# A change to a kernel

A Trainium2 kernel in raw Bass. Each change is traced through the code before it is run; then its result is given, and at the end why.

## The inputs

From the reference program:

~~~python
D_MODEL = 1024
BATCH = 1
SEQ = 512
DEPTH = 2
DEC_BATCH = 8
DEC_SEQ = 4
PAST_LEN = 256
PAGE_SIZE = 128
N_AB = (DEPTH + 1) // 2
N_C = DEPTH // 2
D_A = D_MODEL // 2
H_B = 8
HEAD_DIM = (D_MODEL // 2) // H_B
D_B = H_B * HEAD_DIM
CONV_WIDTH = 31
D_IN_AB = 2 * D_A + 3 * D_B + H_B
D_MIX_AB = D_A + D_B
D_C = D_MODEL
H_C = 8
C_HD = D_C // H_C
CHUNK = 128
Q_BLOCK = 128
D_FF = 4 * D_MODEL
POOL_NUM = 5
POOL_DEN = 4
FORGET_BIAS_MEAN = 3.0
RMS_EPS = 1e-6
LN_EPS = 1e-5
ATTN_SCALE = HEAD_DIM ** -0.5
kernel_name = 'hybrid_conformer_fox_chunkmlp_step'
~~~

The reference program's inputs, by name, type and shape:

~~~text
x_prompt: float32 [1, 512, 1024]
x_sample: float32 [8, 4, 1024]
cache_k: float32 [1, 20, 128, 8, 64]
cache_v: float32 [1, 20, 128, 8, 64]
cache_logf: float32 [1, 20, 128, 8]
state_conv: float32 [1, 8, 30, 512]
page_table: int32 [8, 2]
norm_mix_g: float32 [2, 1024]
norm_ffn_g: float32 [2, 1024]
w_in_ab: float32 [1, 1024, 2568]
b_forget: float32 [1, 8]
q_norm_g: float32 [1, 64]
k_norm_g: float32 [1, 64]
conv_w: float32 [1, 31, 512]
conv_b: float32 [1, 512]
conv_ln_g: float32 [1, 512]
conv_ln_b: float32 [1, 512]
w_out_ab: float32 [1, 1024, 1024]
w_in_c: float32 [1, 1024, 2048]
sgu_ln_g: float32 [1, 1024]
sgu_ln_b: float32 [1, 1024]
w_spatial: float32 [1, 8, 128, 128]
b_spatial: float32 [1, 8, 128]
w_out_c: float32 [1, 1024, 1024]
w_ff_up: float32 [2, 1024, 4096]
w_ff_down: float32 [2, 4096, 1024]
~~~

## The kernel

This version passes the check below. Parts that the changes do not touch are left out, as marked.

~~~python
from contextlib import ExitStack
import concourse.bass as bass
from concourse import mybir
F32 = mybir.dt.float32
F32R = mybir.dt.float32r
BF16 = mybir.dt.bfloat16
I32 = mybir.dt.int32
# ... lines 8 to 14 stand in the diff
RMS_EPS = 1e-6
LN_EPS = 1e-5
INPUTS = ["x_prompt", "x_sample", "cache_k", "cache_v", "cache_logf", "state_conv", "page_table",
# ... lines 18 to 20 left out
def output_shapes(a):
    batch, seq, d = a["x_prompt"]
    nb, nq, _ = a["x_sample"]
    nab, _, _, heads, hd = a["cache_k"]
# ... lines 25 to 35 left out
        self.engine, self.sem, self.count = engine, sem, 0
# ... lines 37 to 40 left out
def build(nc, i, o):
    D = i["x_prompt"].shape[2]
    S = i["x_prompt"].shape[1]
    NB, NQ, _ = i["x_sample"].shape
    H, HD = i["cache_k"].shape[3:]
    PAGE = i["cache_k"].shape[2]
    PAGES = i["page_table"].shape[1]
    TAPS = i["conv_w"].shape[1]
    HIST = TAPS - 1
    DA = i["conv_w"].shape[2]
    FF = i["w_ff_up"].shape[2]
    NS = NB * NQ
    T = NS + S
    HALF = T // 2
    KT = D // P
    CT = DA // P
    QT = S // P
    TT = QT + 1
    CHUNKS = FF // D
    PAIRS = H // 2
    HQ = H * NQ
    NEWC = PAGES * PAGE
    KS = NEWC + NS
    assert (D, S, NS, H, HD, PAGE, PAGES) == (1024, 512, 32, 8, 64, 128, 2) and HQ == 32
    def tok(t):
        return (0, NS) if t == 0 else (NS + P * (t - 1), NS + P * t)
# ... lines 67 to 71 left out
    with ExitStack() as ctx:
        def sem(name):
            return ctx.enter_context(nc.semaphore(name))
        where = [nc.sbuf_base + (-nc.sbuf_base) % 64]
        def at(name, shape, dt, offset):
            return nc.alloc_sbuf_tensor_at(name, shape, dt, offset=offset)
# ... lines 78 to 82 left out
        def sb(name, shape, dt):
            n = 2 if dt == BF16 else 4
            for s in shape[1:]:
                n *= s
            return at(name, shape, dt, room(n))
        TB = T * 4
        xT = sb("xT", [P, KT, T], F32)
# ... lines 90 to 93 left out
        r_all = sb("r_all", [P, T], F32)
        zone_sq = room(3 * TB)
        zone_t = room(4 * TB)
        ident = sb("ident", [P, P], F32)
        tri = sb("tri", [P, P], F32)
        ones = sb("ones", [P, P], F32)
# ... lines 100 to 114 stand in the diff
        glu_new = sb("glu_new", [P, CT, NS], F32)
        zone_e = where[0]
        A_hi, A_lo = at("A_hi", [P, KT, T], F32R, reg1), at("A_lo", [P, KT, T], F32R, reg1 + KT * TB)
# ... lines 118 to 122 left out
        st_nat = at("st_nat", [P, 2, DA], F32, reg2 + TT * D * 4)
        rows = at("rows", [60, P], F32, reg2 + TT * D * 4 + 2 * DA * 4)
        cw_nat = at("cw_nat", [TAPS, DA], F32, reg2 + TT * D * 4 + 2 * DA * 4 + 512)
# ... lines 126 to 129 left out
        ssq = at("ssq", [P, T], F32, zone_sq)
        sq = at("sq", [P, 2, T], F32, zone_sq + TB)
# ... lines 132 to 139 left out
        zone_kT = where[0]
        kT = sb("kT", [P, H, T], F32)
        v_nat = sb("v_nat", [P, TT, H * HD], F32)
# ... lines 143 to 146 left out
        nat_buf = sb("nat_buf", [P, 3, 4, HD + 2], F32)
        zone_pt = where[0]
        lf_pg = at("lf_pg", [P, PAGES, NB, H], F32, spare)
# ... lines 150 to 155 stand in the diff
        self_q = at("self_q", [H * NB, 2, P], F32, reg1 + 5760)
        assert 6784 <= CT * TB
        kc_T = [at(f"kc_T{s}", [P, PAIRS, NEWC], F32, zone_glu + 4096 * s) for s in range(2)]
        v_pg = [at(f"v_pg{b}", [P, PAGES, H * HD], F32, (zone_kT if b < 4 else reg2) + (b % 4) * 2 * TB)
# ... lines 160 to 165 stand in the diff
        pt_sb = at("pt_sb", [1, NB * PAGES], I32, zone_pt + 8192 - 64 - 1536)
        assert zone_pt + 6656 <= nc.sbuf_usable_end
# ... lines 168 to 179 left out
        V_MIX, V_FFN, V_CB, V_CG, V_CL, V_SG, V_SB = [0, 8], [16, 24], 32, 36, 40, 44, 52
        ps = ctx.enter_context(nc.psum_tensor("ps", [P, 8, 512], F32))
        def result(s):
            return ps[:, 2 * s:2 * s + 2, 0:HALF]
        def glu_window(c):
            rows_ = glu_s[:, c, :, :]
            return bass.AP(rows_.tensor, rows_.offset, [list(rows_.ap[0]), [HIST + NQ, NB], [1, NQ], [1, TAPS]])
        def two(ap):
            return ap.rearrange("p (s c) -> p s c", s=2)
        raw_in = [sem(f"raw_in{s}") for s in range(2)]
        hi_done, lo_done, tile_done, evac_done = sem("hi_done"), sem("lo_done"), sem("tile_done"), sem("evac_done")
# ... lines 191 to 194 left out
        xh_done, xl_done, sq_done, ssq_done = sem("xh_done"), sem("xl_done"), sem("sq_done"), sem("ssq_done")
        stat_done, sqrt_done, r_done = sem("stat_done"), sem("sqrt_done"), sem("r_done")
        ah_done, al_done, cyh_done = sem("ah_done"), sem("al_done"), sem("cyh_done")
        consts, vec_in, vec_T, vec_ok = sem("consts"), sem("vec_in"), sem("vec_T"), sem("vec_ok")
        st_in, st_T, bc_in, wfg_in, wfg_ok = sem("st_in"), sem("st_T"), sem("bc_in"), sem("wfg_in"), sem("wfg_ok")
        x_in = [sem(f"x_in{g}") for g in range(4)]
        xc_done, prod_done, psum_red, bd_zero, prep_done, silu_done = (sem("xc_done"), sem("prod_done"), sem("psum_red"),
# ... lines 202 to 208 stand in the diff
        s_done, max_done, exp_done, p_ready, pT_done, pT_evac = (sem("s_done"), sem("max_done"), sem("exp_done"),
                                                                sem("p_ready"), sem("pT_done"), sem("pT_evac"))
        pv_done, mh_done, ml_done = sem("pv_done"), sem("mh_done"), sem("ml_done")
        pt_in, lf_in = sem("pt_in"), sem("lf_in")
        kpg_in = [sem(f"kpg_in{s}") for s in range(2)]
        vpg_in = [sem(f"vpg_in{b}") for b in range(NB)]
        kcT_done, kcT_evac, sc_done = sem("kcT_done"), sem("kcT_evac"), sem("sc_done")
# ... lines 216 to 221 stand in the diff
                                                    sem("w4_ok"), sem("bs_in"))
        g_done, vn_T, vn_ok, mix_done, mix_ok = sem("g_done"), sem("vn_T"), sem("vn_ok"), sem("mix_done"), sem("mix_ok")
# ... lines 224 to 228 left out
        w_in = i["w_in_ab"][0].rearrange("(k p) n -> p k n", p=P)
# ... lines 230 to 234 left out
        def _(sp):
            def load(b, even, lo, hi):
                if not (isinstance(b, int) and b < 2):
                    sp.wait_ge(lo_done, 2 * b - 2)
                for dst, src in (lo, hi):
                    sp.dma_start(w_raw[:, even, dst[0]:dst[1], dst[2]:dst[3]], src).then_inc(raw_in[even], 16)
            def by_rows(w, c0):
                return [((4 * s, 4 * s + 4, 0, 256), w[:, 4 * s:4 * s + 4, c0:c0 + 256]) for s in range(2)]
            for g in range(4):
                c0, c1 = 256 * g, 256 * g + 256
# ... lines 245 to 252 stand in the diff
            n_pool = i["cache_k"].shape[1]
            page = [sp.value_load(pt_sb[0:1, s:s + 1], min_val=0, max_val=n_pool - 1) for s in range(NB * PAGES)]
            lf_rows = i["cache_logf"][0].rearrange("n k h -> (n k) h")
            sp.wait_ge(st_T, 1)
            for b in range(NB):
                for g in range(PAGES):
                    sp.dma_start(lf_pg[:, g, b, :],
                                 lf_rows[bass.ds(page[PAGES * b + g] * PAGE, PAGE), :]).then_inc(lf_in, 16)
# ... lines 261 to 266 left out
            def gather(cache, slot, b, arrived):
                src = cache[0].rearrange("n k h d -> (n k) (h d)")
                for g in range(PAGES):
                    sp.dma_start(slot[:, g, :], src[bass.ds(page[PAGES * b + g] * PAGE, PAGE), :]).then_inc(arrived, 16)
# ... lines 271 to 309 left out
            for g, (c0, c1) in enumerate(((0, 512), (512, 768), (768, 1024))):
                sp.wait_ge(y_ok, c1 // P)
                sp.dma_start(o["y_prompt"][0].rearrange("(t p) d -> p t d", p=P)[:, :, c0:c1],
                             y_nat[:, 1:TT, c0:c1]).then_inc(stored, 16)
                sp.dma_start(o["y_sample"].rearrange("b q d -> (b q) d")[:, c0:c1],
                             y_nat[0:NS, 0, c0:c1]).then_inc(stored, 16)
            sp.wait_ge(stored, 6 * 16)
        @block.gpsimd
        def _(pool):
# ... lines 319 to 323 left out
            link = Chain(pool, pool_seq)
            def mask(ap, pattern, op, base, mult, fill):
                link(pool.affine_select(out=ap, in_=ap, compare_op=op, fill=fill, base=base,
                                        pattern=pattern, channel_multiplier=mult))
            link(pool.memset(ident[:, :], 0.0))
            mask(ident[:, :], [[-1, P]], ALU.not_equal, 0, 1, 1.0)
# ... lines 330 to 336 stand in the diff
            link(pool.memset(ident_b[:, :], 0.0))
            mask(ident_b[:, :], [[-1, P]], ALU.not_equal, 0, 1, 1.0)
            link(pool.memset(mask_b[:, :], 0.0))
            mask(mask_b[:, :], [[-1, P]], ALU.is_ge, 0, 1, NEG)
            link(pool.memset(maskT_b[:, :, :], 0.0))
            for g in range(2):
                m4 = maskT_b[:, g, :].rearrange("p (b h q) -> p b h q", b=4, h=H)
                mask(m4, [[-NQ, 4], [0, H], [0, NQ]], ALU.is_ge, -4 * NQ * g, 1, NEG)
                mask(m4, [[NQ, 4], [0, H], [1, NQ]], ALU.is_ge, 4 * NQ * g, -1, NEG)
            link(pool.memset(sel[:, :, :], 0.0))
# ... lines 347 to 352 stand in the diff
                for k in range(1, KT):
                    pool.wait_ge(sq_done, done + k + 1)
                    if k > 1:
# ... lines 356 to 365 stand in the diff
            link(pool.affine_select(out=lf_exp[:, :, :], in_=logf[0:NS, 0:1, :].broadcast_to([NS, NB, H]),
                                    compare_op=ALU.is_ge, fill=0.0, base=0, pattern=[[-NQ, NB], [0, H]],
                                    channel_multiplier=1))
            pool.affine_select(out=lf_exp[:, :, :], in_=lf_exp[:, :, :], compare_op=ALU.is_ge, fill=0.0,
                               base=NQ - 1, pattern=[[NQ, NB], [0, H]], channel_multiplier=-1).then_inc(lfe_ok, 1)
            for c in range(CT):
# ... lines 372 to 376 left out
                pool.tensor_tensor(prod[c % 2][:, :, :, :], window, taps, ALU.mult).then_inc(prod_done, 1)
            pool.wait_ge(glu_nat_ok, 2)
            for b in range(NB):
                pool.dma_start(o["conv_sample"][0, b, HIST - NQ:, :],
                               glu_nat[NQ * b:NQ * b + NQ, 0, :]).then_inc(glu_stored, 16)
            pool.dma_start(o["conv_prompt"][0, 0], glu_nat[0:HIST, 1, :]).then_inc(glu_stored, 16)
# ... lines 383 to 421 left out
        def _(pe):
            def tile(j, n, hi, lo, first_waits=None, k0=0, kn=KT):
                pe.wait_ge(lo_done, n + 1)
                pe.wait_ge(evac_done, ordinal(n) - 2)
                s = j % 2
                for k in range(KT):
                    if first_waits is not None:
                        first_waits(k)
                    for wt, mv, at_ in ((w_hi, hi, 0), (w_lo, hi, 1), (w_hi, lo, 2)):
                        for half in range(2):
                            mm = pe.matmul(ps[:, 2 * s + half, 0:HALF], wt[:, j % 4, k, :],
                                           mv[:, k, half * HALF:(half + 1) * HALF],
                                           start=(k == 0 and at_ == 0), stop=(k == KT - 1 and at_ == 2))
                mm.then_inc(tile_done, 1)
            def statistics(index):
                pe.wait_ge(ssq_done, (index + 1) * (KT - 1))
                for half in range(2):
# ... lines 439 to 451 stand in the diff
                    pe.wait_ge(xc_done, k - 1)
                for t in range(TT):
                    n, (c0, c1) = (NS if t == 0 else P), tok(t)
                    bank, off = (0, c0) if t < 3 else (1, c0 - tok(3)[0])
                    mm = pe.transpose(ps[:, 2 * (k % 2) + bank, off:off + n], x_nat[0:n, t, P * k:P * k + P],
                                      ident[0:n, 0:n])
                mm.then_inc(tile_done, 1)
            pe.wait_ge(st_in, 32)
            for g in range(2):
                for c in range(CT):
                    mm = pe.transpose(ps[:, 6 + g, 120 * c:120 * c + 4 * HIST], st_nat[0:4 * HIST, g, P * c:P * c + P],
                                      ident[0:4 * HIST, 0:4 * HIST])
# ... lines 464 to 478 stand in the diff
            for j in range(8):
                tile(j, N_GLU + j, A_hi, A_lo, xg_ready(0) if j == 0 else None)
                if j == 0:
                    pe.wait_ge(vec_ok, 4)
# ... lines 483 to 492 stand in the diff
                        for t in range(s + 1, QT):
                            mm = pe.matmul(ps[:, 5, H * t:H * t + H], ones[:, :], logf[:, H * (s + 1):H * (s + 2)],
                                           start=False, stop=(s == t - 1), skip_group_check=True)
                    mm.then_inc(fc_done, 1)
            def forget_sums():
                pe.wait_ge(lf_in, NB * PAGES * 16)
# ... lines 499 to 508 left out
                pe.matmul(f[:, NEWC:KS], lf1, ones[:, 0:NS], start=False, stop=True,
                          skip_group_check=True).then_inc(fs_done, 1)
            def turn_heads(m):
# ... lines 512 to 516 left out
                for h in range(4):
                    mm = pe.transpose(ps[0:HD + 2, 4 + m % 2, P * h:P * h + n], nat_buf[0:n, m % 3, h, :],
# ... lines 519 to 619 left out
            def sample_scores(b):
                g, b4 = b // 4, b % 4
                out = ps[:, g, :]
                if b4 == 0:
# ... lines 624 to 629 left out
                    for c0, c1 in ((0, 128), (128, 256), (256, KS)):
                        pe.matmul(out[:, c0:c1], self_q[:, g, :], ones_row[:, 0:c1 - c0], start=False, stop=False,
                                  skip_group_check=True)
                    pe.matmul(out[:, NEWC:KS], maskT_b[:, g, :], ident_b[0:NS, 0:NS], start=False, stop=False,
                              skip_group_check=True)
# ... lines 635 to 638 left out
                for p2 in range(PAIRS):
                    mm = pe.matmul(out[HQ * b4:HQ * b4 + HQ, 0:NEWC], q_bd[:, p2, b, :], kc_T[b % 2][:, p2, :],
                                   start=False, stop=(p2 == PAIRS - 1), skip_group_check=True)
                mm.then_inc(sc_done, 1)
            def turn_sample(g):
# ... lines 644 to 649 left out
                pe.transpose(out[0:NS, 2 * P:3 * P], prob_s[:, g, NEWC:KS], ident[:, :]).then_inc(spT_done, 1)
            def sample_new_values(g):
# ... lines 652 to 671 stand in the diff
                    turn_pages(b + 1)
                sample_scores(b)
# ... lines 674 to 676 left out
            for b in range(4):
                sample_values(b)
            turn_sample(1)
# ... lines 680 to 690 stand in the diff
            def turn_y(k):
                pe.wait_ge(evac_done, ordinal(N_END - 8 + k))
# ... lines 693 to 698 left out
                pe.transpose(ps[0:NS, 6 + k % 2, 0:P], xT[:, k, 0:NS], ident[:, :]).then_inc(yT_done, 1)
# ... lines 700 to 773 left out
        def _(act):
            link = Chain(act, act_seq)
            def split_hi(j, n, wait=None):
                b = j // 2
                act.wait_ge(raw_in[b % 2], 32 * (n // 4 + 1) if isinstance(n, int) else wait)
                act.activation(w_hi[:, j % 4], w_raw[:, b % 2, :, P * (j % 2):P * (j % 2) + P], ACT.Copy)\
                   .then_inc(hi_done, 1)
            def x_hi(k, gain, hi):
                act.activation(hi[:, k, :], xT[:, k, :], ACT.Copy, scale=vec[:, gain + k:gain + k + 1]).then_inc(xh_done, 1)
            def x_square(k, index):
                if k >= 3:
                    act.wait_ge(ssq_done, index * (KT - 1) + k - 2)
                dst = ssq[:, :] if k == 0 else sq[:, k % 2, :]
                act.activation(dst, xT[:, k, :], ACT.Square).then_inc(sq_done, 1)
# ... lines 788 to 796 left out
            for r0, src in ((V_MIX[0], i["norm_mix_g"].rearrange("l (k p) -> (l k) p", p=P)),
                            (V_FFN[0], i["norm_ffn_g"].rearrange("l (k p) -> (l k) p", p=P)),
                            (V_CB, col(i["conv_b"][0])), (V_CG, col(i["conv_ln_g"][0])),
                            (V_CL, col(i["conv_ln_b"][0])), (V_SG, col(i["sgu_ln_g"][0])),
# ... lines 801 to 813 stand in the diff
                act.activation(xT[:, k, c3:T], ps[:, 2 * (k % 2) + 1, 0:T - c3], ACT.Copy).then_inc(xc_done, 1)
                act.wait_ge(evac_done, k + 1)
# ... lines 816 to 829 stand in the diff
                act.wait_ge(evac_done, ordinal(n))
                if j % 2 == 1:
                    if j >= 3:
                        act.wait_ge(glu_done, j // 2)
                    act.activation(a_f[:, 0, :], t_f[:, 1, :], ACT.Sigmoid).then_inc(sig_done, 1)
# ... lines 835 to 843 stand in the diff
                act.wait_ge(nat_done, m + 1)
                src = ps[0:n, m % 4, 0:256]
                if blk < 4:
                    if m >= 2:
                        act.wait_ge(nat_ready, m - 1)
                    act.activation(nat_sq[0:n, m % 2, :], src, ACT.Square, scale=r_nat[0:n, t:t + 1]).then_inc(nat_sq_done, 1)
                    act.activation(nat_raw[0:n, m % 2, :], src, ACT.Copy, scale=r_nat[0:n, t:t + 1]).then_inc(nat_evac, 1)
                else:
                    act.activation(v_nat[0:n, t, 256 * (blk - 4):256 * (blk - 3)], src, ACT.Copy,
                                   scale=r_nat[0:n, t:t + 1]).then_inc(nat_evac, 1)
            def nat_root(m):
                n = NS if m % TT == 0 else P
                act.wait_ge(nat_rs, m + 1)
                act.activation(n_small[0:n, 2 + m % 2, :], n_small[0:n, m % 2, :], ACT.Sqrt, bias=eps[0:n, 0:1],
                               scale=1.0 / HD).then_inc(nat_sqrt, 1)
# ... lines 859 to 944 left out
            def sample_copy(g):
                act.wait_ge(spT_done, g + 1)
                act.activation(p_sT[:, g, 0:2, :], ps[:, 2, 0:2 * P].rearrange("p (a c) -> p a c", a=2), ACT.Copy)
                act.activation(p_sT[0:NS, g, 2, :], ps[0:NS, 2, 2 * P:3 * P], ACT.Copy).then_inc(spT_evac, 1)
            act.wait_ge(conv_done, CT * TAPS)
            act.wait_ge(glu_nT, 2)
            for b in range(NB):
                page_copy(b, 0)
                page_copy(b, 1)
                if b < CT:
                    act.wait_ge(cy_done, b + 1)
                    act.activation(c_f[:, b, :], c_f[:, b, :], ACT.Silu, bias=vec[:, V_CL + b:V_CL + b + 1],
                                   scale=vec[:, V_CG + b:V_CG + b + 1]).then_inc(silu_done, 1)
# ... lines 958 to 964 left out
            for c in range(CT):
# ... lines 966 to 978 stand in the diff
                round_x(j, V_FFN[0], 1, B_hi)
                split_hi(j, n + 4)
            def ffn_chunk(layer, c, last, after_first=None):
                n0, base = N_FF[layer] + 16 * c, FFA[layer] + 8 * c
                for j in range(16):
# ... lines 984 to 986 left out
                    act.wait_ge(evac_done, ordinal(n))
                    if j < 8:
# ... lines 989 to 991 left out
                        act.activation(A_hi[:, j, :], t_f[:, j % 2, :], ACT.Square).then_inc(ah_done, 1)
# ... lines 993 to 1059 left out
        def _(dve):
            link = Chain(dve, dve_seq)
            def evacuate_to(dst, s, r=True):
                return dve.tensor_tensor(two(dst), result(s), two(r_all[:, :]), ALU.mult)
            def split_lo(j, n):
                dve.wait_ge(hi_done, n + 1)
                dve.tensor_tensor(w_lo[:, j % 4, :, :], w_raw[:, (j // 2) % 2, :, P * (j % 2):P * (j % 2) + P],
                                  w_hi[:, j % 4, :, :].bitcast(F32), ALU.subtract).then_inc(lo_done, 1)
            def rest_x(k, gain, index, hi, lo):
                dve.wait_ge(xh_done, KT * index + k + 1)
                dve.scalar_tensor_tensor(out=lo[:, k, :], in0=xT[:, k, :], scalar=vec[:, gain + k:gain + k + 1],
                                         in1=hi[:, k, :].bitcast(F32), op0=ALU.mult, op1=ALU.subtract)\
                   .then_inc(xl_done, 1)
# ... lines 1073 to 1096 stand in the diff
            for g in range(2):
                for c in range(CT):
                    cp = dve.tensor_copy(glu_s[:, c, 4 * g:4 * g + 4, 0:HIST],
# ... lines 1100 to 1116 stand in the diff
                    if tap == 0:
                        dve.wait_ge(glu_done, c + 1)
                        dve.tensor_scalar(c_f[:, c, NS:T], glu_p[:, c, 0:S], conv_wT[:, c, 0:1],
                                          vec[:, V_CB + c:V_CB + c + 1], ALU.mult, ALU.add).then_inc(conv_done, 1)
                    else:
                        dve.wait_ge(conv_done, u - 1)
                        dve.scalar_tensor_tensor(out=c_f[:, c, NS:T], in0=glu_p[:, c, tap:tap + S],
                                                 scalar=conv_wT[:, c, tap:tap + 1], in1=c_f[:, c, NS:T],
                                                 op0=ALU.mult, op1=ALU.add).then_inc(conv_done, 1)
# ... lines 1126 to 1133 left out
            for j in range(8):
# ... lines 1135 to 1140 left out
                evacuate_to(t_f[:, j % 2, :], j % 2).then_inc(evac_done, 1)
                split_lo(j + 3, n + 3)
                if j == 1:
# ... lines 1144 to 1149 stand in the diff
                    dve.tensor_tensor(glu_p[:, c, HIST:HIST + S], t_f[:, 0, NS:T], a_f[:, 0, NS:T], ALU.mult)
                    dve.tensor_tensor(glu_s[:, c, :, HIST:HIST + NQ],
                                      t_f[:, 0, 0:NS].rearrange("p (b q) -> p b q", b=NB),
                                      a_f[:, 0, 0:NS].rearrange("p (b q) -> p b q", b=NB), ALU.mult)
# ... lines 1154 to 1160 stand in the diff
                    dve.tensor_scalar(f_aug[:, 1, H:TT * H, 1], ps[:, 5, 0:QT * H], -1.0, None, ALU.mult)\
                       .then_inc(fc_ok, 1)
            def sums(m):
                n = NS if m % TT == 0 else P
                dve.wait_ge(nat_sq_done, m + 1)
                dve.tensor_reduce(n_small[0:n, m % 2, :], nat_sq[0:n, m % 2, :].rearrange("p (h d) -> p h d", h=4),
                                  AX_X, ALU.add).then_inc(nat_rs, 1)
# ... lines 1168 to 1231 left out
            for s in range(H * QT):
# ... lines 1233 to 1246 left out
                if s > LN_VAR + 3 and s - LN_VAR - 4 < CT:
                    c = s - LN_VAR - 4
                    dve.tensor_tensor(c_f[:, c, :], c_f[:, c, :], r_all[:, :], ALU.mult).then_inc(cy_done, 1)
            assert next_step[0] >= CT * TAPS
            share(H * QT - 1)
            for c in range(H * QT - LN_VAR - 4, CT):
                dve.tensor_tensor(c_f[:, c, :], c_f[:, c, :], r_all[:, :], ALU.mult).then_inc(cy_done, 1)
            pair_lo(PAIRS - 1)
            def sample_max(g):
                dve.wait_ge(sc_done, 4 * (g + 1))
                dve.tensor_reduce(mx[:, g:g + 1], ps[:, g, 0:KS], AX_X, ALU.max, negate=True).then_inc(smax_done, 1)
            def sample_share(g):
                dve.wait_ge(sexp_done, g + 1)
                link(dve.reciprocal(ri[:, g:g + 1], rs[:, g:g + 1]))
                dve.tensor_scalar(prob_s[:, g, :], prob_s[:, g, :], ri[:, g:g + 1], None, ALU.mult).then_inc(sp_ready, 1)
            for g in range(2):
                sample_max(g)
                sample_share(g)
# ... lines 1265 to 1273 stand in the diff
            for j in range(8):
                n = N_OUT + j
# ... lines 1276 to 1371 left out
~~~

## The check

Each version is built for the chip and then run in the instruction-level simulator with its race detector on. The run must end, and the outputs must be finite and agree with the reference within bounds. A version can fail by a data race, a semaphore race, a deadlock, NaN or inf, wrong values, a read of memory that it has not written, or a refusal by the build. The simulator fills memory that was never written with NaN and refuses most reads of bytes that still belong to an earlier tile. The race detector takes semaphore waits and drains, with what follows from them, as order. Queue order serves between TensorE's matmuls and transposes, except in the row-tile case below; on another engine it does not order a compute instruction's write after an earlier compute instruction's read, whatever the distance. It also counts as data races, when nothing orders them, two engines on one PSUM bank and 32-partition quadrant, reads included; two matmuls from different row tiles of one tiling mode into one bank and quadrant; and two Pool instructions in which different Q7 cores both read or both write the same 16 partitions, the cores being counted from each operand's start partition. A wait on an engine's compute instruction covers its earlier compute instructions. Most reads of SBUF or PSUM bytes last written under another tensor's name are refused, padding included.

## Change 1, to the kernel above

~~~diff
--- before.py
+++ after.py
@@ -8,7 +8,7 @@
 ACT = mybir.ActivationFunctionType
 ALU = mybir.AluOpType
 AX_X = mybir.AxisListType.X
-CONV_GLU, CONV_QK, CONV_V, CONV_ATT = 4, 2, 4, 2
+CONV_GLU, CONV_QK, CONV_V, CONV_ATT = 4, 2, 3, 3
 LN_MEAN, LN_VAR = 18, 23
 P = 128
 NEG = -1.0e30
@@ -100,15 +100,16 @@
         ident_b = sb("ident_b", [P, P], BF16)
         mask_b = sb("mask_b", [P, P], BF16)
         maskT_b = sb("maskT_b", [NS, 2, P], BF16)
+        head_is = sb("head_is", [P, H], F32)
+        heads = sb("heads", [P, 4, H], F32)
         sel = sb("sel", [H * NB, 2, P], F32)
         vec = sb("vec", [P, 60], F32)
         conv_wT = sb("conv_wT", [P, CT, 32], F32)
         qk_gain = sb("qk_gain", [P, 2, HD], F32)
-        bf_b = sb("bf_b", [P, H], F32)
+        bf_c = sb("bf_c", [H, 1], F32)
         eps = sb("eps", [P, 2], F32)
         r_nat = sb("r_nat", [P, TT], F32)
-        wfg = sb("wfg", [P, KT, H], F32)
-        f_small = sb("f_small", [P, 4, TT * H], F32)
+        f_small = sb("f_small", [P, TT * H], F32)
         f_aug = sb("f_aug", [P, 2, TT * H, 2], F32)
         n_small = sb("n_small", [P, 6, 4], F32)
         soft = sb("soft", [P, 4, 4], F32)
@@ -150,6 +151,10 @@
         lf_exp = at("lf_exp", [NS, NB, H], F32, spare + 512)
         spare += 768
         pT = [sb("pT0", [P, 1664], F32), at("pT1", [P, 1664], F32, spare)]
+        wf_raw = at("wf_raw", [P, KT, P], F32, zone_kT)
+        wf_hi = at("wf_hi", [P, KT, P], F32R, zone_kT + 4096)
+        wf_lo = at("wf_lo", [P, KT, P], F32R, zone_kT + 8192)
+        gate = at("gate", [H, 4, T], F32, zone_kT + 12288)
         q_bd = at("q_bd", [P, PAIRS, NB, HQ], F32, reg1)
         kn_T = at("kn_T", [P, PAIRS, NS], F32, reg1 + 4096)
         nf_T = at("nf_T", [H * NB, KS], F32, reg1 + 4608)
@@ -160,6 +165,7 @@
                 for b in range(NB)]
         prod = [at(f"prod{s}", [P, NB, NQ, TAPS], F32, spare + 4 * NS * TAPS * s) for s in range(2)]
         at_s = at("at_s", [P, PAIRS, NS], F32, zone_sq + 8 * KS)
+        own = at("own", [P, 2, H * HD], F32, zone_t)
         assert 768 + 8 * NS * TAPS <= CT * TB and 8 * KS + 512 <= 3 * TB
         p_sT = at("p_sT", [P, 2, 3, P], F32, zone_nb)
         glu_nat = at("glu_nat", [NS, 2, DA], F32, zone_pt)
@@ -202,7 +208,7 @@
                                                                    sem("bd_zero"), sem("prep_done"), sem("silu_done"))
         act_seq, dve_seq, pool_seq = sem("act_seq"), sem("dve_seq"), sem("pool_seq")
         natsq, rn_ms, rn_sqrt, rn_ok = sem("natsq"), sem("rn_ms"), sem("rn_sqrt"), sem("rn_ok")
-        fg_done, z_ok, ln_ok, logf_ok = sem("fg_done"), sem("z_ok"), sem("ln_ok"), sem("logf_ok")
+        logT_ok, log_T, fg_done, z_ok, ln_ok, logf_ok = sem("logT_ok"), sem("log_T"), sem("fg_done"), sem("z_ok"), sem("ln_ok"), sem("logf_ok")
         fc_done, fc_ok = sem("fc_done"), sem("fc_ok")
         sig_done, glu_done, conv_done = sem("sig_done"), sem("glu_done"), sem("conv_done")
         glu_nT, glu_nat_ok = sem("glu_nT"), sem("glu_nat_ok")
@@ -216,6 +222,7 @@
         fs_done, smp_ok, ss_done, smax_done, sexp_done, sp_ready = (sem("fs_done"), sem("smp_ok"), sem("ss_done"),
                                                                   sem("smax_done"), sem("sexp_done"), sem("sp_ready"))
         spT_done, spT_evac, spv_done = sem("spT_done"), sem("spT_evac"), sem("spv_done")
+        own_done, own_T, ats_ok = sem("own_done"), sem("own_T"), sem("ats_ok")
         cm_done, cx_done, cs_done, cv_done, cr_done, cy_done, cyo_done = (sem("cm_done"), sem("cx_done"), sem("cs_done"),
                                                                        sem("cv_done"), sem("cr_done"), sem("cy_done"), sem("cyo_done"))
         ws_in, ws_Tps, ws_ok, w4_ps, w4_ok, bs_in = (sem("ws_in"), sem("ws_Tps"), sem("ws_ok"), sem("w4_ps"),
@@ -245,8 +252,8 @@
                 sp.dma_start(x_nat[0:NS, 0, c0:c1], i["x_sample"].rearrange("b q d -> (b q) d")[:, c0:c1]).then_inc(x_in[g], 16)
                 sp.dma_start(x_nat[:, 1:TT, c0:c1],
                              i["x_prompt"][0].rearrange("(t p) d -> p t d", p=P)[:, :, c0:c1]).then_inc(x_in[g], 16)
-                if g < 2:
-                    load(g, g, *[((0, KT, P * s, P * s + P), w_in[:, :, DA * s + P * g:DA * s + P * g + P])
+                if g % 2 == 1:
+                    load(g // 2, g // 2, *[((0, KT, P * s, P * s + P), w_in[:, :, DA * s + P * (g // 2):DA * s + P * (g // 2) + P])
                                  for s in range(2)])
             sp.dma_start(pt_sb[:, :], i["page_table"].rearrange("(a b) g -> a (b g)", a=1)).then_inc(pt_in, 16)
             sp.wait_ge(pt_in, 16)
@@ -330,7 +337,15 @@
             link(pool.memset(ones[:, :], 1.0))
             link(pool.memset(eps[:, 0:1], RMS_EPS))
             link(pool.memset(eps[:, 1:2], LN_EPS))
+            link(pool.memset(wf_raw[:, :, :], 0.0))
             pool.memset(r_nat[:, :], 1.0).then_inc(consts, 1)
+            for g in range(2):
+                pool.dma_start(st_nat[0:4 * HIST, g, :],
+                               i["state_conv"][0, 4 * g:4 * g + 4].rearrange("b w c -> (b w) c")).then_inc(st_in, 16)
+            pool.dma_start(wf_raw[:, :, 0:H], w_in[:, :, 2 * DA + 3 * H * HD:]).then_inc(wfg_in, 16)
+            pool.dma_start(qk_gain[:, 0, :], i["q_norm_g"][0:1, :].broadcast_to([P, HD])).then_inc(bc_in, 16)
+            pool.dma_start(qk_gain[:, 1, :], i["k_norm_g"][0:1, :].broadcast_to([P, HD])).then_inc(bc_in, 16)
+            pool.dma_start(bf_c[:, :], i["b_forget"].rearrange("a h -> h a")).then_inc(bc_in, 16)
             link(pool.memset(tri[:, :], 1.0))
             mask(tri[:, :], [[1, P]], ALU.is_ge, 0, -1, 0.0)
             link(pool.memset(glu_p[:, :, 0:HIST], 0.0))
@@ -347,6 +362,11 @@
             for g in range(2):
                 mask(sel[:, g, :].rearrange("p (b h q) -> p b h q", b=4, h=H), [[-H, 4], [-1, H], [0, NQ]],
                      ALU.not_equal, -4 * H * g, 1, 1.0)
+            link(pool.memset(heads[:, :, :], 1.0))
+            mask(heads[:, :, :], [[-HQ, 4], [-NQ, H]], ALU.is_ge, 0, 1, 0.0)
+            mask(heads[:, :, :], [[HQ, 4], [NQ, H]], ALU.is_ge, NQ - 1, -1, 0.0)
+            link(pool.tensor_tensor(heads[:, 0:2, :], heads[:, 0:2, :], heads[:, 2:4, :], ALU.add))
+            link(pool.tensor_tensor(head_is[:, :], heads[:, 0, :], heads[:, 1, :], ALU.add))
             pool.memset(f_aug[:, :, :, :], 1.0).then_inc(consts, 1)
             def square_sums():
                 done = norm[0] * KT
@@ -356,10 +376,9 @@
                         pool.wait_ge(ssq_done, norm[0] * (KT - 1) + k - 1)
                     pool.tensor_tensor(ssq[:, :], ssq[:, :], sq[:, k % 2, :], ALU.add).then_inc(ssq_done, 1)
                 norm[0] += 1
-            norm = [0]
-            square_sums()
+            norm = [1]
             pool.wait_ge(logf_ok, 1)
-            logf = f_small[:, 3, :].rearrange("p (t h) -> p t h", h=H)
+            logf = f_small[:, :].rearrange("p (t h) -> p t h", h=H)
             store(o["logf_prompt"][0, 0].rearrange("(t p) h -> p t h", p=P), logf[:, 1:TT, :])
             store(o["logf_sample"][0].rearrange("b q h -> (b q) h"), logf[0:NS, 0, :])
             store(o["conv_sample"][0][:, 0:HIST - NQ, :], i["state_conv"][0][:, NQ:, :])
@@ -439,13 +458,16 @@
                     mm = pe.matmul(ps[:, 6 + half, 0:HALF], ones[:, :], ssq[:, half * HALF:(half + 1) * HALF],
                                    start=True, stop=True)
                 mm.then_inc(stat_done, 1)
+            def turn_vectors():
+                pe.wait_ge(vec_in, 8 * 16)
+                pe.transpose(ps[:, 4, 0:60], rows[:, :], ident[0:60, 0:60])
+                for c in range(CT):
+                    mm = pe.transpose(ps[:, 5, 32 * c:32 * c + TAPS], cw_nat[:, P * c:P * c + P], ident[0:TAPS, 0:TAPS])
+                mm.then_inc(vec_T, 1)
             pe.wait_ge(consts, 1)
-            pe.wait_ge(vec_in, 8 * 16)
-            pe.transpose(ps[:, 4, 0:60], rows[:, :], ident[0:60, 0:60])
-            for c in range(CT):
-                mm = pe.transpose(ps[:, 5, 32 * c:32 * c + TAPS], cw_nat[:, P * c:P * c + P], ident[0:TAPS, 0:TAPS])
-            mm.then_inc(vec_T, 1)
             for k in range(KT):
+                if k == 2:
+                    turn_vectors()
                 pe.wait_ge(x_in[k // 2], 32)
                 if k >= 2:
                     pe.wait_ge(evac_done, k - 1)
@@ -464,15 +486,19 @@
             mm.then_inc(st_T, 1)
             def forget_gates():
                 pe.wait_ge(vec_ok, 2)
-                pe.wait_ge(xc_done, KT)
-                pe.wait_ge(wfg_ok, 1)
-                pe.wait_ge(evac_done, KT)
+                pe.wait_ge(wfg_ok, 2)
+                for k in range(KT):
+                    for wt, mv, at_ in ((wf_hi, A_hi, 0), (wf_lo, A_hi, 1), (wf_hi, A_lo, 2)):
+                        for half in range(2):
+                            mm = pe.matmul(ps[:, 4 + half, 0:HALF], wt[:, k, :], mv[:, k, half * HALF:(half + 1) * HALF],
+                                           start=(k == 0 and at_ == 0), stop=(k == KT - 1 and at_ == 2))
+                mm.then_inc(fg_done, 1)
+            def turn_gates():
+                pe.wait_ge(logT_ok, 1)
                 for t in range(TT):
-                    c0 = 0 if t == 0 else tok(t)[0]
-                    for k in range(KT):
-                        mm = pe.matmul(ps[:, 4, H * t:H * t + H], xT[:, k, c0:c0 + P], wfg[:, k, :],
-                                       start=(k == 0), stop=(k == KT - 1))
-                mm.then_inc(fg_done, 1)
+                    c0, c1 = tok(t)
+                    mm = pe.transpose(ps[0:c1 - c0, 4, H * t:H * t + H], gate[:, 3, c0:c1], ident[0:H, 0:H])
+                mm.then_inc(log_T, 1)
             def xg_ready(index):
                 return lambda k: pe.wait_ge(xl_done, KT * index + k + 1)
             pe.wait_ge(xc_done, KT)
@@ -483,10 +509,12 @@
                     statistics(0)
                 if j == 1:
                     forget_gates()
-                if j == 4:
+                if j == 3:
+                    turn_gates()
+                if j == 5:
                     pe.wait_ge(logf_ok, 1)
                     pe.wait_ge(consts, 2)
-                    logf = f_small[:, 3, :]
+                    logf = f_small[:, :]
                     pe.matmul(ps[:, 5, 0:QT * H], tri[:, :], logf[:, H:TT * H], start=True, stop=False,
                               skip_group_check=True)
                     for s in range(QT - 1):
@@ -652,20 +680,22 @@
                 pe.wait_ge(spT_evac, g + 1)
                 if g == 0:
                     pe.wait_ge(ml_done, PAIRS)
-                out = ps[:, 5, 0:NB * HQ].rearrange("p (b a c) -> p b a c", b=NB, a=PAIRS)
+                else:
+                    pe.wait_ge(cr_done, 1)
+                pe.matmul(ps[:, 5 + g, :], p_sT[0:NS, g, 2, :], v_nat[0:NS, 0, :], start=True, stop=False,
+                          skip_group_check=True)
+            def sample_values(b):
+                g, c = b // 4, HQ * (b % 4)
+                pe.wait_ge(vpg_in[b], 32)
+                for u in range(PAGES):
+                    mm = pe.matmul(ps[c:c + HQ, 5 + g, :], p_sT[:, g, u, c:c + HQ], v_pg[b][:, u, :], start=False,
+                                   stop=(u == PAGES - 1), skip_group_check=True)
+                mm.then_inc(spv_done, 1)
+            def turn_values(g):
+                pe.wait_ge(own_done, g + 1)
                 for p2 in range(PAIRS):
-                    weight = p_sT[0:NS, g, 2, :].rearrange("p (b c) -> p b c", b=4)[:, :, 8 * p2:8 * p2 + 8]
-                    pe.matmul(out[:, 4 * g:4 * g + 4, p2, :], v_nat[0:NS, 0, P * p2:P * p2 + P], weight,
-                              start=(g == 0 and p2 == 0), stop=False, skip_group_check=True)
-            def sample_values(b):
-                g, b4 = b // 4, b % 4
-                pe.wait_ge(vpg_in[b], 32)
-                for p2 in range(PAIRS):
-                    c = HQ * b4 + 8 * p2
-                    for u in range(PAGES):
-                        mm = pe.matmul(ps[:, 5, 32 * b + 8 * p2:32 * b + 8 * p2 + 8], v_pg[b][:, u, P * p2:P * p2 + P],
-                                       p_sT[:, g, u, c:c + 8], start=False, stop=(u == PAGES - 1), skip_group_check=True)
-                mm.then_inc(spv_done, 1)
+                    mm = pe.transpose(ps[:, 3 + g, P * p2:P * p2 + P], own[:, g, P * p2:P * p2 + P], ident[:, :])
+                mm.then_inc(own_T, 1)
             turn_pages(0)
             for b in range(NB):
                 if b + 1 < NB:
@@ -680,11 +710,14 @@
             sample_new_values(1)
             for b in range(4, NB):
                 sample_values(b)
+                if b == 4:
+                    turn_values(0)
+            turn_values(1)
             def merged_ready(k):
                 if k < CT:
                     pe.wait_ge(cyo_done, k + 1)
                 else:
-                    pe.wait_ge(ml_done, PAIRS + 1)
+                    pe.wait_ge(ml_done, PAIRS + 2)
             pe.wait_ge(spT_evac, 2)
             for j in range(8):
                 tile(j, N_OUT + j, A_hi, A_lo, merged_ready if j == 0 else None)
@@ -801,13 +834,6 @@
                             (V_SB, col(i["sgu_ln_b"][0]))):
                 act.dma_start(rows[r0:r0 + src.shape[0], :], src).then_inc(vec_in, 16)
             act.dma_start(cw_nat[:, :], i["conv_w"][0]).then_inc(vec_in, 16)
-            for g in range(2):
-                act.dma_start(st_nat[0:4 * HIST, g, :],
-                              i["state_conv"][0, 4 * g:4 * g + 4].rearrange("b w c -> (b w) c")).then_inc(st_in, 16)
-            act.dma_start(wfg[:, :, :], w_in[:, :, 2 * DA + 3 * H * HD:]).then_inc(wfg_in, 16)
-            act.dma_start(qk_gain[:, 0, :], i["q_norm_g"][0:1, :].broadcast_to([P, HD])).then_inc(bc_in, 16)
-            act.dma_start(qk_gain[:, 1, :], i["k_norm_g"][0:1, :].broadcast_to([P, HD])).then_inc(bc_in, 16)
-            act.dma_start(bf_b[:, :], i["b_forget"][0:1, :].broadcast_to([P, H])).then_inc(bc_in, 16)
             c3 = tok(3)[0]
             for k in range(KT):
                 act.wait_ge(tile_done, k + 1)
@@ -816,14 +842,20 @@
                 act.wait_ge(xc_done, k + 1)
                 act.wait_ge(vec_ok, 1)
                 x_hi(k, V_MIX[0], A_hi)
+                if k == 4:
+                    split_hi(0, 0)
+            split_hi(1, 1)
+            for k in range(KT):
                 x_square(k, 0)
-                if k % 2 == 1:
-                    split_hi(k // 2, k // 2)
+            act.wait_ge(wfg_in, 16)
+            act.activation(wf_hi[:, :, :], wf_raw[:, :, :], ACT.Copy).then_inc(wfg_ok, 1)
+            split_hi(2, 2)
             act.wait_ge(consts, 1)
             for t in range(TT):
                 n = NS if t == 0 else P
                 link(act.activation(x_nat[0:n, t, :], x_nat[0:n, t, :], ACT.Square, accum_out=r_nat[0:n, t:t + 1]))
             root(0)
+            split_hi(3, 3)
             act.activation(r_nat[:, :], r_nat[:, :], ACT.Sqrt, bias=eps[:, 0:1], scale=1.0 / D).then_inc(rn_sqrt, 1)
             for j in range(8):
                 n = N_GLU + j
@@ -835,9 +867,9 @@
                 split_hi(j, n + 4)
                 if j == 1:
                     act.wait_ge(z_ok, 1)
-                    link(act.activation(f_small[:, 1, :], f_small[:, 0, :], ACT.Abs))
-                    link(act.activation(f_small[:, 1, :], f_small[:, 1, :], ACT.Exp, scale=-1.0))
-                    act.activation(f_small[:, 2, :], f_small[:, 1, :], ACT.Ln, bias=1.0).then_inc(ln_ok, 1)
+                    link(act.activation(gate[:, 1, :], gate[:, 0, :], ACT.Abs, bias=bf_c[:, :]))
+                    link(act.activation(gate[:, 1, :], gate[:, 1, :], ACT.Exp, scale=-1.0))
+                    act.activation(gate[:, 2, :], gate[:, 1, :], ACT.Ln, bias=1.0).then_inc(ln_ok, 1)
             def nat_step(m):
                 blk, t = m // TT, m % TT
                 n = NS if t == 0 else P
@@ -966,13 +998,9 @@
                 act.wait_ge(silu_done, c + 1)
                 act.activation(A_hi[:, c, :], c_f[:, c, :], ACT.Copy).then_inc(cyh_done, 1)
             sample_copy(1)
-            act.wait_ge(spv_done, NB)
-            att = ps[:, 5, 0:NB * HQ].rearrange("p (b a h q) -> p a h b q", b=NB, a=PAIRS, h=2)
-            for half in range(2):
-                rows_ = slice(HD * half, HD * half + HD)
-                a_ = act.activation(at_s[rows_, :, :].rearrange("p a (b q) -> p a b q", b=NB), att[rows_, :, half], ACT.Copy)
-            link(a_)
-            act.activation(A_hi[:, CT:KT, 0:NS], at_s[:, :, :], ACT.Copy).then_inc(mh_done, 1)
+            for g in range(2):
+                act.wait_ge(ats_ok, g + 1)
+                act.activation(A_hi[:, CT:KT, 16 * g:16 * g + 16], at_s[:, :, 16 * g:16 * g + 16], ACT.Copy).then_inc(mh_done, 1)
             for j in range(8):
                 n = N_OUT + j
                 act.wait_ge(evac_done, ordinal(n))
@@ -1073,24 +1101,32 @@
             def invert_r(index):
                 dve.wait_ge(sqrt_done, index + 1)
                 link(dve.reciprocal(r_all[:, :], r_all[:, :]))
-            dve.wait_ge(vec_T, 1)
-            dve.tensor_copy(vec[:, :], ps[:, 4, 0:60]).then_inc(vec_ok, 1)
-            dve.tensor_copy(conv_wT[:, :, 0:TAPS], ps[:, 5, 0:32 * CT].rearrange("p (c w) -> p c w", w=32)[:, :, 0:TAPS])\
-               .then_inc(vec_ok, 1)
-            dve.wait_ge(vec_ok, 1)
+            def columns():
+                dve.wait_ge(vec_T, 1)
+                dve.tensor_copy(vec[:, :], ps[:, 4, 0:60]).then_inc(vec_ok, 1)
+                dve.tensor_copy(conv_wT[:, :, 0:TAPS],
+                                ps[:, 5, 0:32 * CT].rearrange("p (c w) -> p c w", w=32)[:, :, 0:TAPS]).then_inc(vec_ok, 1)
+                dve.wait_ge(vec_ok, 1)
             c3 = tok(3)[0]
             for k in range(KT):
                 dve.wait_ge(tile_done, k + 1)
                 dve.tensor_copy(xT[:, k, 0:c3], ps[:, 2 * (k % 2), 0:c3]).then_inc(evac_done, 1)
+                if k == 1:
+                    columns()
                 if k >= 1:
                     rest_x(k - 1, V_MIX[0], 0, A_hi, A_lo)
-                if k >= 2 and k % 2 == 0:
-                    split_lo(k // 2 - 1, k // 2 - 1)
+                if k == 6:
+                    split_lo(0, 0)
             rest_x(KT - 1, V_MIX[0], 0, A_hi, A_lo)
-            dve.wait_ge(wfg_in, 16)
-            dve.tensor_tensor(wfg[:, :, :], wfg[:, :, :],
-                              vec[:, V_MIX[0]:V_MIX[0] + KT].rearrange("p (k a) -> p k a", a=1).broadcast_to([P, KT, H]),
-                              ALU.mult).then_inc(wfg_ok, 1)
+            split_lo(1, 1)
+            for k in range(1, KT):
+                dve.wait_ge(sq_done, k + 1)
+                if k > 1:
+                    dve.wait_ge(ssq_done, k - 1)
+                dve.tensor_tensor(ssq[:, :], ssq[:, :], sq[:, k % 2, :], ALU.add).then_inc(ssq_done, 1)
+            dve.wait_ge(wfg_ok, 1)
+            dve.tensor_tensor(wf_lo[:, :, :], wf_raw[:, :, :], wf_hi[:, :, :].bitcast(F32), ALU.subtract).then_inc(wfg_ok, 1)
+            split_lo(2, 2)
             dve.wait_ge(bc_in, 48)
             link(dve.tensor_scalar(qk_gain[:, 0, :], qk_gain[:, 0, :], float(HD) ** -0.5, None, ALU.mult))
             dve.wait_ge(st_T, 1)
@@ -1100,17 +1136,13 @@
                                          ps[:, 6 + g, 120 * c:120 * c + 4 * HIST].rearrange("p (b w) -> p b w", b=4))
                 cp.then_inc(vec_ok, 1)
             def gates():
-                dve.wait_ge(rn_sqrt, 1)
-                link(dve.reciprocal(r_nat[:, :], r_nat[:, :]))
                 dve.wait_ge(fg_done, 1)
-                for t in range(TT):
-                    z = dve.scalar_tensor_tensor(out=f_small[:, 0, H * t:H * t + H], in0=ps[:, 4, H * t:H * t + H],
-                                                 scalar=r_nat[:, t:t + 1], in1=bf_b[:, :], op0=ALU.mult, op1=ALU.add)
-                z.then_inc(z_ok, 1)
+                dve.tensor_tensor(two(gate[:, 0, :]), ps[0:H, 4:6, 0:HALF], two(r_all[0:H, :]), ALU.mult).then_inc(z_ok, 1)
             def log_forget():
+                dve.wait_ge(z_ok, 1)
+                link(dve.tensor_scalar(gate[:, 3, :], gate[:, 0, :], bf_c[:, :], 0.0, ALU.add, ALU.min))
                 dve.wait_ge(ln_ok, 1)
-                dve.scalar_tensor_tensor(out=f_small[:, 3, :], in0=f_small[:, 0, :], scalar=0.0, in1=f_small[:, 2, :],
-                                         op0=ALU.min, op1=ALU.subtract).then_inc(logf_ok, 1)
+                dve.tensor_tensor(gate[:, 3, :], gate[:, 3, :], gate[:, 2, :], ALU.subtract).then_inc(logT_ok, 1)
             def conv(steps):
                 for u in range(next_step[0], min(next_step[0] + steps, CT * TAPS)):
                     pair, tap, c = u // (2 * TAPS), u % (2 * TAPS) // 2, 2 * (u // (2 * TAPS)) + u % 2
@@ -1144,6 +1176,12 @@
                     gates()
                 if j == 2:
                     log_forget()
+                if j == 3:
+                    dve.wait_ge(rn_sqrt, 1)
+                    link(dve.reciprocal(r_nat[:, :], r_nat[:, :]))
+                if j == 4:
+                    dve.wait_ge(log_T, 1)
+                    dve.tensor_copy(f_small[:, :], ps[:, 4, 0:TT * H]).then_inc(logf_ok, 1)
                 if j % 2 == 1:
                     c = j // 2
                     dve.wait_ge(sig_done, c + 1)
@@ -1154,7 +1192,7 @@
                     dve.tensor_tensor(glu_new[:, c, :], t_f[:, 0, 0:NS], a_f[:, 0, 0:NS], ALU.mult).then_inc(glu_done, 1)
                 if 4 <= j:
                     conv(CONV_GLU)
-                if j == 5:
+                if j == 6:
                     dve.wait_ge(fc_done, 1)
                     dve.wait_ge(consts, 2)
                     dve.tensor_copy(f_aug[:, 0, H:TT * H, 0], ps[:, 5, 0:QT * H])
@@ -1265,9 +1303,29 @@
             for c in range(CT):
                 dve.wait_ge(cyh_done, c + 1)
                 dve.tensor_tensor(A_lo[:, c, :], c_f[:, c, :], A_hi[:, c, :].bitcast(F32), ALU.subtract).then_inc(cyo_done, 1)
-            dve.wait_ge(mh_done, PAIRS + 1)
-            dve.tensor_tensor(A_lo[:, CT:KT, 0:NS], at_s[:, :, :], A_hi[:, CT:KT, 0:NS].bitcast(F32), ALU.subtract)\
-               .then_inc(ml_done, 1)
+            def own_heads(g):
+                dve.wait_ge(spv_done, 4 * (g + 1))
+                dve.tensor_tensor(own[:, g, :].rearrange("p (h d) -> p h d", h=H),
+                                  ps[:, 5 + g, :].rearrange("p (h d) -> p h d", h=H),
+                                  head_is[:, :].rearrange("p (h a) -> p h a", a=1).broadcast_to([P, H, HD]),
+                                  ALU.mult).then_inc(own_done, 1)
+            def gather_heads(g):
+                dve.wait_ge(own_T, g + 1)
+                for p2 in range(PAIRS):
+                    a_ = dve.tensor_reduce(at_s[:, p2, 16 * g:16 * g + 16].rearrange("p (b q) -> p b q", b=4),
+                                           ps[:, 3 + g, P * p2:P * p2 + P].rearrange("p (b h q) -> p b q h", b=4, h=H),
+                                           AX_X, ALU.add)
+                a_.then_inc(ats_ok, 1)
+            def sampled_lo(g):
+                dve.wait_ge(mh_done, PAIRS + 1 + g)
+                dve.tensor_tensor(A_lo[:, CT:KT, 16 * g:16 * g + 16], at_s[:, :, 16 * g:16 * g + 16],
+                                  A_hi[:, CT:KT, 16 * g:16 * g + 16].bitcast(F32), ALU.subtract).then_inc(ml_done, 1)
+            own_heads(0)
+            gather_heads(0)
+            sampled_lo(0)
+            own_heads(1)
+            gather_heads(1)
+            sampled_lo(1)
             def add_to_x(k, n, s):
                 dve.wait_ge(tile_done, ordinal(n))
                 dve.tensor_tensor(two(xT[:, k, :]), result(s), two(xT[:, k, :]), ALU.add).then_inc(evac_done, 1)
~~~

### Trace

1. The hunks in order.
- Conv step counts change from 4,2,4,2 to 4,2,3,3.
- New tensors are `head_is`, `heads` and `bf_c`. `wfg` and `bf_b` go, and `f_small` shrinks to [P, 40].
- `wf_raw`, `wf_hi`, `wf_lo` and `gate` alias `zone_kT`. `own` aliases `zone_t`.
- New semaphores are `logT_ok`, `log_T`, `own_done`, `own_T` and `ats_ok`.
- SP moves the weight loads to g = 1 and 3.
- Pool memsets `wf_raw`, takes over the state, forget-weight and gain DMAs, builds `head_is`, and drops the first `square_sums`.
- PE defers `turn_vectors` to k == 2. `forget_gates` goes into banks 4 and 5, `turn_gates` into bank 4, the cumulative sum to j == 5, sample values into banks 5+g, and `turn_values` into banks 3+g.
- ACT reorders splits and squares, copies `wf_hi`, runs the gate chain on `gate`, and copies `at_s` per group.
- DVE gains `columns`, the `ssq` sums, `wf_lo`, the gate maths, `tensor_copy(f_small[:, :], ps[:, 4, 0:TT * H])` and the head gather.

2. Start-up. Can the deferred vector turn deadlock?
- PE turns k = 0 and 1, then `turn_vectors` waits only for `consts` and `vec_in`.
- ACT at k = 0 waits for `vec_ok` 1.
- DVE evacuates k = 0 and 1, then `columns()` waits for `vec_T` and raises `vec_ok`.
- PE at k = 2 waits for `evac_done` 1 and `xc_done` 1, both raised before those waits. No cycle forms.

3. Split ring.
- `split_hi(0,0)` waits for `raw_in[0]` 32, loaded at g = 1. `split_hi(1,1)` has b = 0 and n // 4 + 1 = 1, so it needs the same 32.
- `split_hi(2,2)` and `split_hi(3,3)` need `raw_in[1]` 32, loaded at g = 3.
- DVE runs `split_lo(0,0)` at k == 6, then (1,1) and (2,2). The loop's `split_lo(j + 3, n + 3)` supplies the fourth.
- `hi_done` and `lo_done` still count in the order 0, 1, 2, 3.

4. Squares. Is `sq[:, k % 2, :]` overwritten before it is added?
- `x_square(3)` waits for `ssq_done` 1, which is the add of k = 1, the reader of slot 1. k = 7 waits for 5, the add of k = 5.
- k = 2 is the first write of slot 0.
- DVE's add k waits for `sq_done` k + 1 and `ssq_done` k − 1, giving 7 increments.
- `norm = [1]` makes Pool's next pass start from 7. Its first add waits for a `sq_done` value reached only later, so the two incrementing engines are separated.

5. Forget weights.
- `link(pool.memset(wf_raw...))` precedes the Pool DMA. The body of `Chain` is left out.
- The source columns start at 1024 + 1536 = 2560 and run to 2568, which is 8 columns.
- Each of the three weight tensors is 8·128·4 = 4096 bytes, matching the offsets. `gate` takes 4·544·4 = 8704 bytes, ending at 20992.
- `kT` is 17408 bytes, so `gate` reaches 3584 bytes into `v_nat`. The ACT writes of `v_nat` wait on `nat_done`, which PE raises after `turn_gates`. The writer of `kT` is left out.
- `wfg_ok` is raised to 1 by ACT, then to 2 by DVE after waiting for 1. PE waits for 2.
- The DMA into `bf_c` moves 8 single elements from a rearranged [1, 8] source. The Trainium skill, "DMA: Bandwidth & Descriptors", says a non-contiguous last dim lowers to one descriptor per element. Whether the builder refuses this form is not shown.

6. `forget_gates` banks.
- It writes banks 4 and 5 after `vec_ok` 2, which covers both `columns()` copies out of those banks.
- `A_lo` readiness follows from tile 0's `xg_ready` waits on the same queue.
- `gates()` waits for `fg_done` and reads partitions 0 to 7, with one PSUM input.
- The gain is already in `A_hi` and `A_lo`, and `r_all` supplies the norm factor.
- ACT forms |z + b|, then exp of the negative, then ln(1 + ·). DVE forms min(z + b, 0) minus that, which is log sigmoid.
- ACT reads `bf_c` after `z_ok`, and DVE raises `z_ok` after `wait_ge(bc_in, 48)`.

7. `turn_gates`.
- It waits for `logT_ok`, which follows `gates()` through `z_ok`, so bank 4 is free.
- t = 0: `tok(0)` is (0, 32). The output is `ps[0:32, 4, 0:8]`.
- t = 1: (32, 160), output `ps[0:128, 4, 8:16]`.
- t = 4: (416, 544), output `ps[0:128, 4, 32:40]`.

8. The copy `dve.tensor_copy(f_small[:, :], ps[:, 4, 0:TT * H])` reads 128 partitions by 40 columns. Are partitions 32 to 127 of columns 0 to 7 unwritten?
- `turn_gates` does not write them.
- `forget_gates` wrote `ps[:, 4, 0:272]` with a stationary operand of 128 columns, so all 128 partitions were written under the name `ps`.
- Weight columns 8 to 127 are zero from the memset, so those outputs are 0.0.
- The Trainium skill, "PSUM — Partial Sum Buffer", says `first_mm` clears bits and not data, so the zeros stay readable. This suspicion closes.

9. Cumulative sum.
- At j == 5 PE waits for `logf_ok`, raised by DVE at j == 4. Bank 5's last reader, `gates()`, is covered by that wait.
- DVE at j == 6 waits for `fc_done`.
- DVE's j == 4 wait on `log_T` needs PE past tile 3 and `logT_ok` from DVE's j == 2, which needs `ln_ok` from ACT's j == 1. All of these lie earlier.
- The `r_nat` reciprocal at j == 3 precedes later evacuations on DVE.

10. `head_is`.
- The first mask keeps p − 32a − 4h ≥ 0. The second keeps 3 + 32a + 4h − p ≥ 0.
- Partition 37 gives a = 1, h = 1. Summing over a yields the head indicator for rows ordered (b h q).
- Operands share partitions and each step is linked before `consts` reaches 2.

11. Sample values.
- g = 0 writes all of bank 5 with `start=True` from 32 rows. `sample_values(b)` accumulates on quadrant b % 4, at c = 0, 32, 64, 96.
- The first matmul is a 32-row tile at row 0 and the following ones use 128 rows, a different tiling mode at the same row.
- g = 1 uses bank 6 after `cr_done` 1. Its incrementer and bank 6's later statistics use are left out.
- `own_heads(0)` waits for `spv_done` 4 and reads bank 5 while PE writes bank 6.

12. `turn_values`.
- g = 0 writes bank 3 and g = 1 writes bank 4, each after `own_done`. Earlier readers of those banks in this phase are left out.
- `gather_heads` sums over h, leaving each column's own head.
- Tile 0 writes banks 0 and 1, and waits at k = 4 for `ml_done` 6, after both gathers. Tile 1 then writes banks 2 and 3 safely.
- `mh_done` reaches 5 and 6 per group, matching `sampled_lo`.

13. `own` takes 4096 of `zone_t`'s 8704 bytes. Do earlier readers of that zone finish first?
- `t_f` and `a_f` appear to live there, but their declarations are left out.
- `own_heads(0)` waits on `spv_done`, which follows PE, ACT and DVE work of the attention phase.
- Later `t_f` use writes before it reads.

14. Conv counts. The assertion needs 124 steps. GLU gives 16 steps, and V gives up one step per trip while attention gains one per trip over up to 32 trips. The trip counts and the ordering against `LN_MEAN` = 18 are left out.

15. Weighing. No printed line gives a certain fault. The riskiest new access is the full-height read of bank 4 into `f_small`, closed by the 128-column zero-padded `forget_gates` matmul. Residual risks are, in order, an unseen reader of `zone_t`, `zone_kT` or banks 3, 4 and 6 racing a new write, then the conv schedule, then a build refusal of the `bf_c` DMA. The version is expected to pass.

Verdict before the run: it passes the check (chance of passing: 57 in 100).

### Result

The version failed with a data race.

~~~text
RaceCondition: Single-core race (core 0)
READ(glu_p_100) without proper synchronization with prior op WRITE(glu_p_100) which is Pool instruction #21, but this READ is only synchronized with Pool instructions through #12.
Prior Instruction I-933 :  PL Memset wait:S[pool_seq]>=8 out=[dt.float32@glu_p_100_set:[[2168, 128], [542, 4], [1, 30]]] mode=Const constant=0  update:S[pool_seq]++1
Current Instruction I-11559 : DVE TensorScalarPtr wait:S[glu_done]>=1 out=[dt.float32@c_f_86_set+32:[[2176, 128], [1, 512]]] in=[dt.float32@glu_p_100_set:[[2168, 128], [1, 512]], dt.float32@conv_wT_64_set:[[128, 128], [1, 1]], dt.float32@vec_63_set+32:[[60, 128], [1, 1]]] op0=AluOpType.mult reverse0=False op1=AluOpType.add reverse1=False apply_transpose=False is_tensor_scalar_addr=False is_scalar_tensor_tensor=False is_tensor_tensor_scan=False negate_second_output=False  update:S[conv_done]++1
~~~

## Trying a fix

The message sets DVE's first conv step, which reads `glu_p[:, c, 0:S]`, against Pool's `memset(glu_p[:, :, 0:HIST], 0.0)`, a write of 30 columns. The write is Pool instruction #21; DVE is synchronised with Pool only through #12. `glu_done` covers DVE's own product in columns `HIST` onward, not the zero history in front. Before the change Pool ran `square_sums()` after this memset, so its `ssq_done` increments carried the memset through `statistics(0)` and `sqrt_done` to DVE. `norm = [1]` and the new DVE sums removed that path. `conv(CONV_GLU)` starts at j == 4, while DVE's `dve.wait_ge(consts, 2)` stands at j == 6 and PE's at j == 5. DVE needs a Pool completion after the memset before its first conv step. `consts` 2 is one, so the j == 4 block can wait for it. The other printed Pool constants used by PE or DVE after set-up, `tri` and `f_aug`, already have that wait.

~~~diff
--- before.py
+++ after.py
@@ -1181,4 +1181,5 @@
                     link(dve.reciprocal(r_nat[:, :], r_nat[:, :]))
                 if j == 4:
+                    dve.wait_ge(consts, 2)
                     dve.wait_ge(log_T, 1)
                     dve.tensor_copy(f_small[:, :], ps[:, 4, 0:TT * H]).then_inc(logf_ok, 1)
~~~

The wait comes before every conv step, and `consts` reaches 2 only after the linked memset, so all reads of the zero history are ordered. Pool's printed path to that increment waits only on its own chain, so no cycle with DVE should form, and no count changes. The remaining risk is a second fault that this early stop hid: unseen readers of banks 3, 4 and 6, the reused zones, or the shifted conv schedule. Chance of passing: 70 in 100.

The patched version passed the check.

The pass confirms that the missing Pool order was the only fault the check stopped at; the patched version was not run on a chip. The patch cures it, though the wait also covers the later masks and the `f_aug` memset and holds DVE's copy into `f_small`, which does not need it. Directly before `conv(CONV_GLU)` would serve too. The try's route through `sqrt_done` rests on the left-out `root`. Its list "`tri` and `f_aug`" is short: `ident_b`, `maskT_b` and `head_is` are also read, later than those waits.

## Why change 1 failed

The check's rule decides: across engines only waits and drains, and what follows from them, give order. Both the memset and its reader stand in the passing kernel, where Pool's first `square_sums()` came between them; printed lines carried that order to DVE. On ACT `x_square(3, 0)` waited for `ssq_done` 1 before `split_hi(1, 1)` raised `hi_done`, and DVE's `split_lo(1, 1)` waited for that.

The Trainium skill, "Trainium Architecture — The Big Picture", says engines synchronise only through semaphores and unsynchronised access to the same memory is a real hazard. A chip is exposed too: a late memset leaves stale bytes in the 30 history columns of a chunk. Whether Pool is ever that late is not run.

The trace in hindsight. Step 4 examined the move of the sums to DVE only for the reuse of `sq` and for its counts: "the two incrementing engines are separated". The counts are right, but the step did not ask what else a Pool increment ordered for the engines downstream.

Step 14 reached `conv` but only counted steps. No step paired the `glu_p` memset with its reader, although `if 4 <= j: conv(CONV_GLU)` starts two trips before `dve.wait_ge(consts, 2)` at j == 6. Listing the readers of each tensor that Pool fills between `consts` 1 and 2 would have shown the gap.

Step 15's expectation of a pass is therefore false, and its list of risks omits `glu_p`. The memset, its reader and the late wait are all printed; only the message rules out another wait in the left-out lines. The residual risks it names remain in the patched version and did not trip the check.

To carry over. When work that increments a semaphore moves off an engine, list what that engine wrote or read earlier, such as start-up memsets, and find for each conflicting later access on another engine an order, direct or through a third engine, that still holds.
